# A change to a kernel

A Trainium2 kernel in raw Bass. Each change is traced through the code before it is run; then its result is given, and at the end why.

## The inputs

From the reference program:

~~~python
D_MODEL = 1024
BATCH = 1
SEQ = 256
DEPTH = 2
GRID_W = 64
CTX_LEN = 256
HEAD_DIM = 64
N_Q_HEADS = 12
N_KV_HEADS = 4
Q_PER_KV = N_Q_HEADS // N_KV_HEADS
ATTN_WIDTH = N_Q_HEADS * HEAD_DIM
KV_WIDTH = N_KV_HEADS * HEAD_DIM
N_FOURIER_GROUPS = 4
FOURIER_GROUP_DIM = 64
FOURIER_WIDTH = N_FOURIER_GROUPS * FOURIER_GROUP_DIM
MIX_WIDTH = ATTN_WIDTH + FOURIER_WIDTH
EVEN_IN_WIDTH = ATTN_WIDTH + 2 * KV_WIDTH + FOURIER_WIDTH
EVEN_SPLITS = (ATTN_WIDTH, ATTN_WIDTH + KV_WIDTH, ATTN_WIDTH + 2 * KV_WIDTH)
CONV_WIDTH = D_MODEL
CONV_K = 3
D_FF = 2816
N_EXPERTS = 8
TOP_K = 2
D_EXPERT = 3584
Q_BLOCK = 128
ROPE_THETA = 10000.0
ROPE_AXIS_DIM = HEAD_DIM // 2
NORM_EPS = 1e-6
N_EVEN = (DEPTH + 1) // 2
N_ODD = DEPTH // 2
kernel_name = 'hybrid_fourier_gqa_shortconv_moe_dit'
_drawn_inputs = setup_inputs
def setup_inputs(seed: int = 0) -> dict:
    key = jax.random.key(seed)
    ks = jax.random.split(key, 21)
    D = D_MODEL
    f32 = jnp.float32
    return {
        'x': jax.random.normal(ks[0], (BATCH, SEQ, D), f32),
        'c': jax.random.normal(ks[1], (BATCH, D), f32),
        'ctx': jax.random.normal(ks[2], (BATCH, CTX_LEN, D), f32),
        'c_ctx': jax.random.normal(ks[3], (D,), f32),
        'ada_w': _normal(ks[4], (DEPTH, D, 6 * D), D),
        'ada_b': 0.02 * jax.random.normal(ks[5], (DEPTH, 6 * D), f32),
        'norm_w': 1.0 + 0.05 * jax.random.normal(ks[6], (DEPTH, 4, D), f32),
        'e_w_in': _normal(ks[7], (N_EVEN, D, EVEN_IN_WIDTH), D),
        'e_q_gain': 1.0 + 0.05 * jax.random.normal(ks[8], (N_EVEN, HEAD_DIM), f32),
        'e_k_gain': 1.0 + 0.05 * jax.random.normal(ks[9], (N_EVEN, HEAD_DIM), f32),
        'e_w_out': _normal(ks[10], (N_EVEN, MIX_WIDTH, D), MIX_WIDTH),
        'e_ffn_gate': _normal(ks[11], (N_EVEN, D, D_FF), D),
        'e_ffn_up': _normal(ks[12], (N_EVEN, D, D_FF), D),
        'e_ffn_down': _normal(ks[13], (N_EVEN, D_FF, D), D_FF),
        'o_w_in': _normal(ks[14], (N_ODD, D, 3 * CONV_WIDTH), D),
        'o_conv_w': _normal(ks[15], (N_ODD, CONV_K, CONV_WIDTH), CONV_K),
        'o_w_out': _normal(ks[16], (N_ODD, CONV_WIDTH, D), CONV_WIDTH),
        'o_router': _normal(ks[17], (N_ODD, D, N_EXPERTS), D),
        'o_exp_gate': _normal(ks[18], (N_ODD, N_EXPERTS, D, D_EXPERT), D),
        'o_exp_up': _normal(ks[19], (N_ODD, N_EXPERTS, D, D_EXPERT), D),
        'o_exp_down': _normal(ks[20], (N_ODD, N_EXPERTS, D_EXPERT, D), D_EXPERT),
    }
def setup_inputs(seed=0):
    import zlib
    import numpy as np
    out = dict(_drawn_inputs(seed))
    spreads = {}
    factors = {'e_q_gain': 3.7, 'e_k_gain': 2.891}
    for name, (base, spread) in spreads.items():
        noise = np.random.default_rng([zlib.crc32(name.encode()), seed]).standard_normal(out[name].shape)
        drawn = base * np.exp(spread * noise) if base else spread * noise
        out[name] = jnp.asarray(drawn.astype(out[name].dtype))
    for name, factor in factors.items():
        out[name] = (out[name] * factor).astype(out[name].dtype)
    return out
~~~

## The kernel

This version passes the check below. Parts that the changes do not touch are left out, as marked.

~~~python
from contextlib import ExitStack
import numpy as np
import concourse.bass as bass
from concourse import mybir
P = 128
D = 1024
KD = D // P
SEQ = 256
TB = SEQ // P
CTX = 256
NKB = (SEQ + CTX) // P
HD = 64
# ... lines 13 to 17 left out
D_FF = 2816
NF = D_FF // P
E = 8
DE = 3584
NFE = DE // P
# ... lines 23 to 26 left out
BANK = 512
# ... lines 28 to 89 left out
def build(nc, stream, x_in, ctx_in, vecs, consts, rope, dft, gains, ada_b, norm_w, late, out):
    ctx = ExitStack()
    with ctx:
        def sb(name, shape, dt=F32):
            return ctx.enter_context(nc.sbuf_tensor(name, shape, dt))
        def sem(name):
            return ctx.enter_context(nc.semaphore(name))
# ... lines 97 to 99 left out
        xn = sb("xn", [P, TB, D])
        aT = sb("aT", [P, NFE * SEQ])
        hTe = sb("hTe", [P, KD, SEQ])
        wide_acc = sb("acc", [P, 8 * D])
        acc = wide_acc[:, 0:6 * D]
# ... lines 105 to 119 left out
        ps = ctx.enter_context(nc.psum_tensor("ps", [P, 8, BANK], F32))
# ... lines 121 to 124 left out
        ctx_x = hTe[:, :, :].rearrange("p k t -> p (k t)").rearrange("p (b d) -> p b d", b=TB)
        hTc = acc[:, 4096:6144].rearrange("p (k t) -> p k t", k=KD)
        kT = acc[:, 4096:5120].rearrange("p (j t) -> p j t", j=NKV // 2)
        mod_part = xn[:, :, :].rearrange("p b (h n) -> p (b h) n", h=2)
        qT = hTe[:, 0:PAIRS, :]
        mixT = hT
        q_tok = aT[:, 0:1536].rearrange("p (b n) -> p b n", b=TB)
        k_tok = aT[:, 1536:2560].rearrange("p (b n) -> p b n", b=NKB)
        probs = xn[:, :, :].rearrange("p b (h n) -> p (b h) n", h=2)
        probsT = aT[:, 0:2048].rearrange("p (r n) -> p r n", r=4)
        v_tok = aT[:, 2560:3584].rearrange("p (b n) -> p b n", b=NKB)
        f_tok = aT[:, 3584:4096].rearrange("p (b n) -> p b n", b=TB)
        dftL = aT[:, 4096:5120].rearrange("p (b n) -> p b n", b=TB)
        dftD = aT[:, 5120:5376].rearrange("p (b n) -> p b n", b=2)
        roped = aT[:, 5376:5888]
        rope_t = aT[:, 5888:6400].rearrange("p (w c b n) -> p w c b n", w=2, c=2, b=TB)
        gain_t = aT[:, 6400:6656].rearrange("p (w c n) -> p w c n", w=2, c=2)
        rotated = aT[:, 6656:7168]
        fA = [roped, rotated]
        red_rows = rotated
        gated = hTe[:, 0:4, :]
        gated_e = hT[:, 0:4, :].rearrange("p (r k) t -> p r k t", r=2)
        aT_e = aT[:, :].rearrange("p (u b n) -> p u b n", b=2, n=256)
# ... lines 148 to 153 stand in the diff
        zeros, empties = aT[:, 5632:6656], aT[:, 5632:5664]
        slot_list = acc[:, 4096:4192].rearrange("p (c w) -> p c w", w=2)
        entry = acc[:, 4192:4200].rearrange("p (b j w) -> p b j w", b=TB, w=2)
        ramp = acc[:, 4304:4561]
        selT = acc[:, 4608:5120].rearrange("p (b t) -> p b t", b=2)
        sel = acc[:, 5120:5632].rearrange("p (b s) -> p b s", b=TB)
        before, beats = acc[:, 5632:5760], acc[:, 5760:5888]
        iota, iota1 = ramp[:, 0:SEQ], ramp[:, 1:SEQ + 1]
        duel = acc[:, 2048:2304].rearrange("p (b e h f) -> p b e h f", b=TB, e=E, h=2)
        router_s = acc[:, 5888:5952].rearrange("p (k e) -> p k e", e=E)
        shift_r = acc[:, 5952:6016].rearrange("p (e k) -> p e k", e=E)
        shift_sum, shift_logit = acc[:, 6016:6024], acc[:, 6024:6032]
        junk = hTe[:, :, :].rearrange("p k t -> p (k t)").rearrange("p (b d) -> p b d", b=TB)
        def small(a, n, w):
            return acc[:, 4200 + a:4200 + a + 2 * n].rearrange("p (b e) -> p b e", b=TB)[:, :, 0:w]
        logit, rank, first, second, chosen = (small(16 * i, 8, 8) for i in range(5))
        slot_of = small(80, 8, 8)
        landed = [sem(f"landed{s}") for s in range(RING)]
        landed_odd = [sem(f"landed_odd{s}") for s in range(RING)]
        used = [sem(f"used{s}") for s in range(RING)]
        landed_more = [sem(f"landed_more{h}") for h in range(HOMES - 2 * RING)]
        given_back = [sem(f"given_back{h}") for h in range(HOMES)]
        small_in, x_in_s, ctx_in_s, tables_in = sem("small_in"), sem("x_in"), sem("ctx_in"), sem("tables_in")
        rows_in, bias_in, late_in = sem("rows_in"), sem("bias_in"), sem("late_in")
        acc_zero, tables_ok, psum_zero, eps_ok = sem("acc_zero"), sem("tables_ok"), sem("psum_zero"), sem("eps_ok")
        silu_ok, mod_sums, mod_ok = sem("silu_ok"), sem("mod_sums"), sem("mod_ok")
        dchain, achain, pchain = sem("dve_chain"), sem("act_chain"), sem("pool_chain")
        root, xn_ok, xT_ok, x_ok = sem("root"), sem("xn_ok"), sem("xT_ok"), sem("x_ok")
        hT_act, hT_dve, raw_act, raw_dve = sem("hT_act"), sem("hT_dve"), sem("raw_act"), sem("raw_dve")
        proj, square, ssum, qk_root = sem("proj"), sem("square"), sem("ssum"), sem("qk_root")
        head_ok, v_ok = sem("head_ok"), sem("v_ok")
        kT_ps, kT_ok, fA_ps, fA_ok, qT_ps, qT_ok, f_ps, f_ok = (
            sem(n) for n in ("kT_ps", "kT_ok", "fA_ps", "fA_ok", "qT_ps", "qT_ok", "f_ps", "f_ok"))
        score, negmax, prob, probT_ps, probT_ok, pv, o_ok = (
            sem(n) for n in ("score", "negmax", "prob", "probT_ps", "probT_ok", "pv", "o_ok"))
        y_ps, norm_p, mod_rows, mod_part_ok = (
            sem(n) for n in ("y_ps", "norm_p", "mod_rows", "mod_part_ok"))
        red_ps, red_ok, rows_ok, ada_acc = sem("red_ps"), sem("red_ok"), sem("rows_ok"), sem("ada_acc")
        gu_ps, silu_out, a_ok = sem("gu_ps"), sem("silu_out"), sem("a_ok")
        c_out, z_ok, conv_ps = sem("c_out"), sem("z_ok"), sem("conv_ps")
        logit_ps, exp_in, exp_out, chosen_ok, rank_ps, width_ok = (
            sem(n) for n in ("logit_ps", "exp_in", "exp_out", "chosen_ok", "rank_ps", "width_ok"))
        sel_ok, gather_ps, hTe_act, hTe_dve = (
            sem(n) for n in ("sel_ok", "gather_ps", "hTe_act", "hTe_dve"))
        e_ps, e_silu, e_a, eT_ps, eT_ok, selT_ok, ye_ps, ye_act, ye_dve = (
            sem(n) for n in ("e_ps", "e_silu", "e_a", "eT_ps", "eT_ok", "selT_ok", "ye_ps", "ye_act", "ye_dve"))
# ... lines 200 to 205 stand in the diff
            sem(n) for n in ("returned", "y_zero", "y_back", "y_more_back", "y_both", "comb_part"))
        def slot(what):
            return ring[:, AT[what] % RING, :]
        def wait_landed(eng, what):
            n = AT[what]
            eng.wait_ge(landed[n % RING], 16 * (n // RING + 1))
        def used_up(ins, what):
            ins.then_inc(used[AT[what] % RING], 1)
# ... lines 214 to 224 left out
        def result(width, b):
            if WIDTHS.index(width) < WIDE:
                return y_slot[:, 0, b * BANK:(b + 1) * BANK]
# ... lines 228 to 234 left out
        def part_stat(kind, post, b):
            c = 64 + 2 * (6 * kind + TB * post + b)
# ... lines 237 to 239 left out
        att = sb("att", [P, 3, TB * NQ])
        rt = sb("rt", [P, 8, TB])
        def hcols(i, blk):
            c = sum(HEADS[:blk])
            return hstat[:, i, c:c + HEADS[blk]]
# ... lines 245 to 250 stand in the diff
            sp.dma_start(vec[:, :], vecs).then_inc(small_in, 16)
            sp.dma_start(cst[:, :], consts).then_inc(small_in, 16)
            sp.dma_start(x[:, :, :], x_in.rearrange("(b p) d -> p b d", p=P)).then_inc(x_in_s, 16)
            def load(n, s):
# ... lines 255 to 276 left out
            for p in range(HALVES):
# ... lines 278 to 282 left out
                elif home == 2 * RING:
                    sp.wait_ge(red_ps, 13)
# ... lines 285 to 299 left out
            for b in range(TB):
                for h in range(2):
                    sp.wait_ge(x_ok, 2 * (3 * TB + b) + h + 1)
                    sp.dma_start(out[b * P:(b + 1) * P, h * BANK:(h + 1) * BANK],
                                 x[:, b, h * BANK:(h + 1) * BANK]).then_inc(stored, 16)
            sp.wait_ge(stored, 16 * 2 * TB)
        @block.gpsimd
        def _(pool):
            pool.memset(acc[:, 0:4096], 0.0).then_inc(pchain, 1)
# ... lines 309 to 311 left out
            pool.wait_ge(pchain, 1)
            pool.dma_start(acc[0:1, 0:4096], ada_b[0:1, 2048:6144]).then_inc(bias_in, 16)
            wait_landed(pool, ("mod", 3))
            pool.dma_start(dftL, dft[:, 0:1024].rearrange("p (b n) -> p b n", b=TB)).then_inc(tables_in, 16)
            pool.dma_start(dftD, dft[:, 1024:1280].rearrange("p (b n) -> p b n", b=2)).then_inc(tables_in, 16)
            for i in range(2):
                pool.dma_start(gg[:, i, :], norm_w[2 * i + 1:2 * i + 2, :].to_broadcast([P, D])).then_inc(rows_in, 16)
# ... lines 319 to 327 stand in the diff
            pool.dma_start(slot_table.rearrange("(p r) w -> p (r w)", p=P), empties).then_inc(table_empty, 16)
            pool.wait_ge(table_empty, 16)
            pool.memset(zeros, 0.0).then_inc(pchain, 1)
            pool.wait_ge(pchain, 4)
# ... lines 332 to 337 stand in the diff
            pool.wait_ge(red_ps, 13)
            pool.dma_start(ramp, late[:, 0:257]).then_inc(late_in, 16)
            pool.dma_start(acc[:, 5632:5888], late[:, 257:513]).then_inc(late_in, 16)
            pool.wait_ge(xn_ok, 5 * TB)
            pool.dma_start(rows_store.rearrange("(b p) d -> p b d", p=P), xn[:, :, :]).then_inc(rows_out_s, 16)
# ... lines 343 to 360 left out
            for b, o in enumerate((1, 5)):
# ... lines 362 to 391 left out
        def _(act):
# ... lines 393 to 397 left out
            def rms(src, junk, st, n):
                link(act.activation(junk, src, ACT.Square, accum_out=st[0]))
                act.activation(st[1], st[0], ACT.Sqrt, bias=eps[:, 0:1], scale=1.0 / n).then_inc(root, 1)
# ... lines 401 to 408 left out
            for j in range(4):
                act.activation(hT[:, 2 * j:2 * j + 2, :].rearrange("p k t -> p (k t)"), ps[:, j, :],
                               ACT.Copy).then_inc(raw_act, 1)
            def take_mod(n):
                act.wait_ge(mod_rows, n + 1)
                act.activation(mod_part[:, n, :], ps[:, 4 + n % 2, :], ACT.Copy).then_inc(mod_part_ok, 1)
# ... lines 415 to 429 left out
            def take_queries(j):
                act.activation(qT[:, 2 * j:2 * j + 2, :].rearrange("p k t -> p (k t)"), ps[:, 4 + j, :],
                               ACT.Copy).then_inc(qT_ok, 1)
            for blk in range(8):
# ... lines 434 to 439 left out
                act.activation(dst, ps[:, blk, 0:nh * HD], ACT.Square).then_inc(square, 1)
                if blk < NKB:
                    act.activation(v_tok[:, blk, :], ps[:, blk, 256:512], ACT.Copy).then_inc(v_ok, 1)
                elif blk >= 6:
                    act.activation(f_tok[:, blk % 2, :], ps[:, blk, 256:512], ACT.Copy).then_inc(v_ok, 1)
# ... lines 445 to 447 left out
                if blk == 5:
                    for j in range(NKV // 2):
                        act.wait_ge(kT_ps, j + 1)
                        act.activation(kT[:, j, :], ps[:, j, :], ACT.Copy).then_inc(kT_ok, 1)
# ... lines 452 to 455 left out
            for n in range(TB * NQ + 3):
                m = n - 3
                if m >= 0:
# ... lines 459 to 461 left out
                    act.activation(probsT[:, m % 4, :], ps[:, 4 + m % 2, :], ACT.Copy).then_inc(probT_ok, 1)
                if n < TB * NQ:
# ... lines 464 to 466 left out
                    act.activation(probs[:, n % 4, :], ps[:, n % 4, :], ACT.Exp, bias=att[:, 0, n:n + 1],
                                   accum_out=att[:, 1, n:n + 1]).then_inc(prob, 1)
                if n == 1:
                    act.wait_ge(qT_ps, 2)
                    take_queries(2)
                if n == 4:
                    act.wait_ge(f_ps, 1)
                    act.activation(mixT[:, 6:8, :].rearrange("p k t -> p (k t)"), ps[:, 7, :],
# ... lines 475 to 486 stand in the diff
                st, part = pre_stat(pre, b), part_stat(1, post, b)
                act.wait_ge(x_ok, 2 * (TB * post + b) + 1)
                link(act.activation(xn[:, b, 0:BANK], x[:, b, 0:BANK], ACT.Square, accum_out=part[0]))
                act.activation(part[1], part[0], ACT.Identity, bias=eps[:, 0:1], scale=1.0 / D)
                act.wait_ge(x_ok, 2 * (TB * post + b) + 2)
                links[0] += 1
                act.activation(xn[:, b, BANK:D], x[:, b, BANK:D], ACT.Square, accum_out=st[0]).then_inc(achain, 1)
            def root_x(post, pre, b):
                st, part = pre_stat(pre, b), part_stat(1, post, b)
                act.wait_ge(achain, links[0])
                act.activation(st[1], st[0], ACT.Sqrt, bias=part[1], scale=1.0 / D).then_inc(root, 1)
            def post_pre(post, pre):
                for b in range(TB):
                    rms_y(post, b)
                    squares_x(post, pre, b)
                    root_x(post, pre, b)
                    act.wait_ge(xT_ok, TB * pre + b + 1)
                    if pre == 2 and b == 0:
                        act.wait_ge(red_ok, 3)
                    for k in range(KD // 2):
                        act.activation(hT[:, k, b * P:(b + 1) * P], ps[:, 4 + 2 * b, k * P:(k + 1) * P],
                                       ACT.Identity, bias=ab[:, pre, 1, k:k + 1],
                                       scale=ab[:, pre, 0, k:k + 1]).then_inc(hT_act, 1)
            post_pre(0, 2)
# ... lines 511 to 516 stand in the diff
                if j >= 2:
                    act.wait_ge(z_ok, j - 1)
                act.activation(conv_c[:, j % 2, :], ps[:, 2 * (j % 2), SEQ:2 * SEQ], ACT.Copy).then_inc(c_out, 1)
            for b in range(TB):
                rms_y(2, b)
                squares_x(2, 4, b)
                act.wait_ge(xT_ok, 4 * TB + b + 1)
                act.activation(hT[:, 0:KD // 2, b * P:(b + 1) * P],
                               ps[:, 4 + 2 * b, :].rearrange("p (k t) -> p k t", k=KD // 2),
                               ACT.Copy).then_inc(hT_act, KD // 2)
# ... lines 527 to 529 left out
            def take_gather(count):
                for k in range(KD // 2):
                    if k % 2 == 0:
                        act.wait_ge(gather_ps, count + k // 2 + 1)
                    act.activation(hTe[:, k, :], ps[:, k // 2, (k % 2) * SEQ:(k % 2 + 1) * SEQ], ACT.Identity,
                                   bias=ab[:, 4, 1, k:k + 1], scale=ab[:, 4, 0, k:k + 1]).then_inc(hTe_act, 1)
            for k in range(KD // 2):
                if k % 2 == 0:
                    act.wait_ge(gather_ps, k // 2 + 1)
                act.activation(hTe[:, k, 0:P], ps[:, k // 2, (k % 2) * SEQ:(k % 2) * SEQ + P], ACT.Identity,
# ... lines 540 to 542 left out
            which = act.alloc_register("act_which")
# ... lines 544 to 548 left out
            with act.Fori(0, E) as e:
                act.reg_alu(which, widths, 7, ALU.bitwise_and)
                act.reg_alu(widths, widths, 3, ALU.logical_shift_right)
                def take_turned(u):
                    act.wait_ge(eT_ps, e * GU_UNITS + u + 1)
                    act.activation(aT_e[:, u, :, :].rearrange("p b n -> p (b n)"), ps[:, 6 + u % 2, :],
                                   ACT.Copy).then_inc(eT_ok, 1)
# ... lines 556 to 580 left out
                for b in (1, 0):
                    act.wait_ge(ye_ps, e * 4 + 4 - 2 * b)
                    act.activation(y_slot[:, b, 0:BANK], ps[:, 4 + 2 * b, :], ACT.Copy).then_inc(ye_act, 1)
# ... lines 584 to 611 left out
        def _(dve):
# ... lines 613 to 620 left out
            def norm_rows(src, dst, st):
# ... lines 622 to 624 left out
                dve.tensor_scalar(dst, src, st[2], None, ALU.mult).then_inc(xn_ok, 1)
            dve.wait_ge(x_in_s, 16)
            for b in range(TB):
                norm_rows(x[:, b, :], xn[:, b, :], pre_stat(0, b))
            dve.wait_ge(small_in, 32)
            def shift_scale(h):
                ks = slice(KD // 2 * h, KD // 2 * (h + 1))
                dve.wait_ge(mod_sums, h + 1)
                b0 = vec[:, V_B0:V_B0 + 16].rearrange("p (s k) -> p s k", s=2)[:, :, ks]
                link(dve.tensor_tensor(mods0[:, :, ks, :], ps[:, 6, 0:32].rearrange("p (s k v) -> p s k v", s=2, v=2)[:, :, ks, :],
                                       b0.unsqueeze(3).to_broadcast([P, 2, KD // 2, 2]), ALU.add))
                for v in range(2):
                    dve.tensor_copy(ab[:, v, 1, ks], mods0[:, 0, ks, v])
                    last = dve.scalar_tensor_tensor(out=ab[:, v, 0, ks], in0=mods0[:, 1, ks, v], scalar=1.0,
                                                    in1=vec[:, V_G + ks.start:V_G + ks.stop], op0=ALU.add, op1=ALU.mult)
                    if v == 0:
                        link(last)
                        dve.wait_ge(raw_act, 4)
                        for k in range(ks.start, ks.stop):
                            dve.tensor_scalar(hT[:, k, :], hT[:, k, :], ab[:, 0, 0, k:k + 1], ab[:, 0, 1, k:k + 1],
                                              ALU.mult, ALU.add).then_inc(hT_dve, 1)
# ... lines 646 to 650 left out
            dve.wait_ge(xT_ok, 2 * TB)
            for j in range(4):
                dve.tensor_copy(hTc[:, 2 * j:2 * j + 2, :].rearrange("p k t -> p (k t)"),
                                ps[:, 4 + j, :]).then_inc(raw_dve, 1)
            shift_scale(1)
# ... lines 656 to 663 stand in the diff
                    last = dve.scalar_tensor_tensor(out=dst, in0=slot(what)[:, k * D:(k + 1) * D][:, cols],
                                                    scalar=silu_c[:, 4 * h + k, 0:1], in1=dst,
                                                    op0=ALU.mult, op1=ALU.add)
                    if k < 3 or cols.stop < D:
                        link(last)
                if parts[-1] < 3 or cols.stop < D:
                    return
                used_up(last, what)
# ... lines 672 to 674 left out
            def head_block(blk):
# ... lines 676 to 683 left out
                dve.tensor_reduce(hcols(0, blk), heads, AX, ALU.add).then_inc(ssum, 1)
# ... lines 685 to 695 left out
                for a in range(2):
                    part = dst.rearrange("p (h x a d) -> p h x a d", x=2, a=2, d=16)[:, :, :, 1 - a, :]
# ... lines 698 to 701 left out
                dve.tensor_tensor(dst, roped[:, 0:nh * HD], rotated[:, 0:nh * HD], ALU.add).then_inc(head_ok, 1)
# ... lines 703 to 735 left out
            def gate_half(i, bank):
                half = gg[:, i // 2, (i % 2) * BANK:(i % 2 + 1) * BANK]
                dve.tensor_tensor(half, half, ps[:, bank, :], ALU.mult).then_inc(red_ok, 1)
            def rows_out(bank):
                dve.tensor_copy(red_rows, ps[:, bank, :]).then_inc(rows_ok, 1)
            def factors(pre, bank, g):
                def blocks(a):
                    return a.rearrange("p (r m) -> p r m", m=4)
                src = ps[:, bank, 0:16].rearrange("p (m r) -> p r m", r=4)
                dve.tensor_copy(blocks(ab[:, pre, 1, :]), src[:, 0:2, :])
                dve.scalar_tensor_tensor(out=blocks(ab[:, pre, 0, :]), in0=src[:, 2:4, :], scalar=1.0,
                                         in1=blocks(vec[:, V_G + KD * g:V_G + KD * (g + 1)]), op0=ALU.add,
                                         op1=ALU.mult).then_inc(red_ok, 1)
            dve.wait_ge(rows_in, 32)
            for i in range(2):
                dve.wait_ge(red_ps, i + 1)
# ... lines 752 to 754 left out
            dve.wait_ge(red_ps, 3)
            rows_out(2)
            def attention_factors():
                dve.wait_ge(red_ps, 4)
                factors(2, 2, 1)
# ... lines 760 to 767 stand in the diff
                dve.wait_ge(root, roots[0])
                link(dve.reciprocal(st[2], st[1]))
                for h in range(2):
# ... lines 771 to 778 stand in the diff
                        last_factors()
                    dve.wait_ge(xT_ok, TB * pre + b + 1)
                    for k in range(KD // 2, KD):
                        dve.tensor_scalar(hT[:, k, b * P:(b + 1) * P], ps[:, 5 + 2 * b, (k % 4) * P:(k % 4 + 1) * P],
                                          ab[:, pre, 0, k:k + 1], ab[:, pre, 1, k:k + 1], ALU.mult,
                                          ALU.add).then_inc(hT_dve, 1)
            post_pre(0, 2, attention_factors)
# ... lines 786 to 788 left out
            for j in range(NF):
                dve.wait_ge(silu_out, j + 1)
                dve.tensor_tensor(aT[:, j * SEQ:(j + 1) * SEQ], gated[:, j % 4, :], ps[:, j % 4, SEQ:2 * SEQ],
                                  ALU.mult).then_inc(a_ok, 1)
                if j == 3:
                    for i in range(2):
                        dve.wait_ge(red_ps, 5 + i)
# ... lines 796 to 806 stand in the diff
                dve.wait_ge(c_out, j + 1)
                link(dve.tensor_tensor(conv_in[:, r, 1:SEQ + 1], conv_c[:, r, :], ps[:, 2 * r + 1, 0:SEQ], ALU.mult))
                link(dve.tensor_scalar(conv_s[:, r, :], conv_in[:, r, 0:SEQ], vec[:, V_CONV + j:V_CONV + j + 1],
                                       None, ALU.mult))
                for t in (1, 2):
                    c = V_CONV + KD * t + j
                    link(dve.scalar_tensor_tensor(out=conv_s[:, r, :], in0=conv_in[:, r, t:t + SEQ],
                                                  scalar=vec[:, c:c + 1], in1=conv_s[:, r, :], op0=ALU.mult,
                                                  op1=ALU.add))
                dve.tensor_tensor(aT[:, j * SEQ:(j + 1) * SEQ], conv_s[:, r, :], ps[:, 2 * r, 0:SEQ],
# ... lines 817 to 819 left out
            dve.wait_ge(red_ps, 9)
            rows_out(7)
            dve.wait_ge(rows_in, 64)
            for i in range(4):
                dve.wait_ge(red_ps, 10 + i)
                gate_half(i, i)
            dve.wait_ge(red_ps, 14)
            factors(4, 0, 3)
# ... lines 828 to 832 left out
            dve.tensor_reduce(shift_sum, shift_r, AX, ALU.add).then_inc(router_ok, 1)
# ... lines 834 to 861 left out
            dve.tensor_tensor(rt[:, 3, :], rt[:, 1, :], rt[:, 0, :], ALU.subtract).then_inc(exp_in, 1)
# ... lines 863 to 879 left out
            def take_gather(count):
                for k in range(KD // 2, KD):
                    if k % 2 == 0:
                        dve.wait_ge(gather_ps, count + k // 2 + 1)
                    dve.tensor_scalar(hTe[:, k, :], ps[:, k // 2, (k % 2) * SEQ:(k % 2 + 1) * SEQ],
                                      ab[:, 4, 0, k:k + 1], ab[:, 4, 1, k:k + 1], ALU.mult,
                                      ALU.add).then_inc(hTe_dve, 1)
            for k in range(KD // 2, KD):
                if k % 2 == 0:
                    dve.wait_ge(gather_ps, k // 2 + 1)
                dve.tensor_scalar(hTe[:, k, 0:P], ps[:, k // 2, (k % 2) * SEQ:(k % 2) * SEQ + P],
                                  ab[:, 4, 0, k:k + 1], ab[:, 4, 1, k:k + 1], ALU.mult, ALU.add).then_inc(hTe_dve, 1)
# ... lines 892 to 909 left out
            widths, which, wide, list0, list1 = (
# ... lines 911 to 915 left out
            def weigh():
# ... lines 917 to 926 left out
                dve.wait_ge(lists_in, 16 * sum(P // n for _, n in LAYOUTS))
# ... lines 928 to 932 left out
            with dve.Fori(0, E) as e:
# ... lines 934 to 954 left out
                for b in (1, 0):
                    dve.wait_ge(ye_ps, e * 4 + 3 - 2 * b)
                    dve.tensor_copy(y_slot[:, b, BANK:2 * BANK], ps[:, 5 + 2 * b, :]).then_inc(ye_dve, 1)
# ... lines 958 to 960 left out
        def _(pe):
# ... lines 962 to 994 left out
            def project_in(blk, ks):
                unit = ("win", 0 if blk < 4 else 1 if blk < 6 else 2)
                lhs, lhs_ok = (hTc, hT_act) if blk in (2, 3) else (hT, hT_dve)
# ... lines 998 to 1118 left out
            for i in range(2):
                pe.matmul(ps[:, i, :], ones, acc[:, i * BANK:(i + 1) * BANK], start=True, stop=True).then_inc(red_ps, 1)
            def sum_rows(c, bank, before=None):
# ... lines 1122 to 1126 left out
                last.then_inc(red_ps, 1)
            def columns(bank):
# ... lines 1129 to 1131 left out
                last.then_inc(red_ps, 1)
            def turn(pre, b, before=None):
                if pre < 4:
                    pe.wait_ge(xn_ok, TB * pre + b + 1)
                else:
                    pe.wait_ge(x_ok, 2 * (TB * 2 + b) + 1)
                rows = xn if pre < 4 else x
                for k in range(KD):
                    if pre == 4 and k == KD // 2:
                        pe.wait_ge(x_ok, 2 * (TB * 2 + b) + 2)
                    last = pe.transpose(ps[:, 4 + 2 * b + k // 4, (k % 4) * P:(k % 4 + 1) * P],
                                        rows[:, b, k * P:(k + 1) * P], ident)
                    if k == 0 and before:
                        used_up(last, before)
                last.then_inc(xT_ok, 1)
            def wait_hT(pre, b, k):
                half = KD // 2
                pe.wait_ge(hT_act if k < half else hT_dve, KD + KD * (pre - 2) + half * b + k % half + 1)
            def project(units, per_unit, nblocks, lhs, pre, inserted, lhs_ok=None):
                for b in range(TB):
                    for k in range(nblocks):
                        unit = units[k // per_unit]
                        if b == 0 and k % per_unit == 0:
                            wait_landed(pe, unit)
                        w = slot(unit).rearrange("p (k n) -> p k n", k=per_unit)
                        if (b, k) in inserted:
                            inserted[b, k]()
                        if b == 0 and lhs_ok is not None:
                            pe.wait_ge(lhs_ok, k + 1)
                        for h in (0, 1) if k < nblocks - 4 else (0,):
                            last = pe.matmul(ps[:, 4 + 2 * b + h, :], lhs(k)[:, b * P:(b + 1) * P],
                                             w[:, k % per_unit, h * BANK:(h + 1) * BANK],
                                             start=(k == 0), stop=(k == nblocks - 1))
                        if b == TB - 1 and k % per_unit == per_unit - 1 and k < nblocks - 4:
                            used_up(last, unit)
                    last.then_inc(y_ps, 1)
                    for k in range(nblocks - 4, nblocks):
                        unit = units[k // per_unit]
                        w = slot(unit).rearrange("p (k n) -> p k n", k=per_unit)
                        if b == 1 and k == nblocks - 2:
                            turn(pre, 0)
                        last = pe.matmul(ps[:, 5 + 2 * b, :], lhs(k)[:, b * P:(b + 1) * P], w[:, k % per_unit, BANK:D],
                                         start=(k == 0), stop=(k == nblocks - 1))
                        if b == TB - 1 and k % per_unit == per_unit - 1 and k < nblocks - 1:
                            used_up(last, unit)
                    last.then_inc(y_ps, 1)
# ... lines 1178 to 1182 left out
            def columns_attention():
                pe.wait_ge(rows_ok, 1)
# ... lines 1185 to 1187 left out
            def gu_products(j, t0, t1, before=None):
                w = slot(("gu", j // 2)).rearrange("p (f g k n) -> p f g k n", f=2, g=2, k=KD)
                for g in range(2):
                    for k in range(KD):
                        last = pe.matmul(ps[:, j % 4, g * SEQ + t0:g * SEQ + t1], w[:, j % 2, g, k, :],
                                         hT[:, k, t0:t1], start=(k == 0), stop=(k == KD - 1))
                        if before and (g, k) == (0, 0):
                            used_up(last, before)
# ... lines 1196 to 1199 left out
            for j in range(4):
                if j == 2:
                    wait_landed(pe, ("gu", 1))
                if j == 3:
                    turn(2, 1, ("wout", 1))
# ... lines 1205 to 1209 left out
            for j in range(4, NF):
                if j % 2 == 0:
                    wait_landed(pe, ("gu", j // 2))
                pe.wait_ge(a_ok, j - 3)
                gu_products(j, 0, SEQ, None if j % 2 else ("gu", j // 2 - 1)).then_inc(gu_ps, 1)
                if j == 5:
                    pe.wait_ge(ada_acc, 8)
                    for i in range(2):
                        c = 3 * D + i * BANK
                        pe.matmul(ps[:, 4 + i, :], ones, acc[:, c:c + BANK], start=True, stop=True).then_inc(red_ps, 1)
            pe.wait_ge(ada_acc, 8 + 4)
            sum_rows(0, 7, ("gu", NF // 2 - 1))
            pe.wait_ge(red_ok, 5)
            def columns_ffn():
# ... lines 1224 to 1231 stand in the diff
                w = slot(("owin", i // 4)).rearrange("p (f k n) -> p f k n", f=4, k=KD)
                bank, c = (2 * (j % 2) + 1, 0) if part == 2 else (2 * (j % 2), part * SEQ)
                for k in range(KD):
                    last = pe.matmul(ps[:, bank, c + t0:c + t1], w[:, i % 4, k, :], hT[:, k, t0:t1],
                                     start=(k == 0), stop=(k == KD - 1))
                    if k == 0 and i % 4 == 0 and i >= 8:
                        used_up(last, ("owin", i // 4 - 1))
# ... lines 1239 to 1242 left out
            for i in range(6):
                if i == 3:
                    turn(3, 1, ("down", -(-NF // 4) - 1))
# ... lines 1246 to 1250 left out
            for i in range(3 * KD):
# ... lines 1252 to 1259 left out
                elif i == 3:
                    used_up(last, ("owin", 0))
            pe.wait_ge(ada_acc, 8 + 12)
            sum_rows(3 * D, 7, ("owin", 5))
            def gates_conv():
                pe.wait_ge(z_ok, KD)
                for i in range(4):
                    c = (5 if i >= 2 else 2) * D + (i % 2) * BANK
                    pe.matmul(ps[:, i, :], ones, acc[:, c:c + BANK], start=True, stop=True).then_inc(red_ps, 1)
            def columns_conv():
                pe.wait_ge(rows_ok, 3)
# ... lines 1271 to 1335 left out
            widths, which, pair, at = (pe.alloc_register(f"pe_{n}") for n in ("widths", "which", "pair", "expert"))
# ... lines 1337 to 1363 left out
            def turn(e, width, u, tile):
                pe.wait_ge(e_a, e * GU_UNITS + u + 1)
                if u >= 2:
                    pe.wait_ge(eT_ok, e * GU_UNITS + u - 1)
                for b, (s0, n) in enumerate(BLOCKS[width]):
                    if n == 32 and u % 2 == 0:
                        continue
                    for c in range(0, P, tile):
                        last = pe.matmul(ps[c:c + tile, 6 + u % 2, b * 256:b * 256 + P],
                                         aT_e[:, u, b, c:c + tile], ident, start=True, stop=True)
                last.then_inc(eT_ps, 1)
            def gate_up(e, width):
                for u in range(GU_UNITS):
# ... lines 1377 to 1394 left out
                    for b, (s0, n) in enumerate([] if is_wide(width) else BLOCKS[width]):
# ... lines 1396 to 1398 left out
                        bank = 2 * (u % 2) + b
# ... lines 1400 to 1424 left out
            def down(e, width):
# ... lines 1426 to 1428 left out
                for d in range(NFE // 4):
# ... lines 1430 to 1435 left out
                    for b, h in passes:
# ... lines 1437 to 1440 left out
                        bank = 4 + 2 * b + h if is_wide(width) else 4 + b
# ... lines 1442 to 1476 left out
            def combine(width):
# ... lines 1478 to 1481 left out
                for b, (s0, n) in enumerate(blocks):
                    cols = min(D // (P // n), BANK)
                    for part in range(BANK // cols):
                        if part:
                            pe.wait_ge(comb_part, 4 * part)
                        final = b == len(blocks) - 1 and part == BANK // cols - 1
                        for i in range(4):
# ... lines 1489 to 1495 left out
                            if final:
                                last.then_inc(y_ps, 1)
# ... lines 1498 to 1507 left out
            def enter_first(width):
                with nc.body(f"first{width}", parent=program, valid_engines=on_pe):
                    if is_wide(width):
# ... lines 1511 to 1513 left out
                        gather(slice(P, SEQ)).then_inc(rows_free, 1)
# ... lines 1515 to 1550 left out
def kernel(**inputs):
# ... lines 1552 to 1567 left out
    for n, (kind, *j) in enumerate(ORDER):
# ... lines 1569 to 1573 left out
        elif kind in ("ada0", "ada1"):
            layer = int(kind[3])
# ... lines 1576 to 1638 left out
~~~

## The check

Each version is built for the chip and then run in the instruction-level simulator with its race detector on. The run must end, and the outputs must be finite and agree with the reference within bounds. A version can fail by a data race, a semaphore race, a deadlock, NaN or inf, wrong values, a read of memory that it has not written, or a refusal by the build. The simulator fills memory that was never written with NaN and refuses most reads of bytes that still belong to an earlier tile.

## Change 1, to the kernel above

~~~diff
--- before.py
+++ after.py
@@ -148,6 +148,14 @@
         conv_in = hTe[:, :, :].rearrange("p k t -> p (k t)")[:, 0:2 * (SEQ + 2)].rearrange("p (r n) -> p r n", r=2)
         conv_c = hTe[:, 4:6, :]
         conv_s = hTe[:, 6:8, :]
+        kDown = aT[:, 0:NF * SEQ].rearrange("p (j t) -> p j t", t=SEQ)
+        token_sums = [xn[:, 0, 0:768].rearrange("p (i k t) -> p i k t", i=3, t=P),
+                      hTe[:, :, :].rearrange("p k t -> p (k t)")[:, 0:768].rearrange("p (i k t) -> p i k t", i=3, t=P)]
+        weight_sums = [[acc[:, 3 * D:4 * D].rearrange("p (k n) -> p k n", n=BANK),
+                        acc[:, 4 * D:5 * D].rearrange("p (k n) -> p k n", n=BANK)],
+                       [acc[:, 5 * D:6 * D].rearrange("p (k n) -> p k n", n=BANK),
+                        hTe[:, 4:8, :].rearrange("p k t -> p (k t)").rearrange("p (k n) -> p k n", n=BANK)]]
+        y_other, y_part = xn[:, 1, 0:BANK], xn[:, 1, BANK:D]
         y_sum = xn
         y_more = hTe[:, :, :].rearrange("p k t -> p (k t)").rearrange("p (b d) -> p b d", b=TB)
         y_slot = acc[:, 2048:4096].rearrange("p (b d) -> p b d", b=2)
@@ -200,6 +208,8 @@
         table_empty, entries_ok, table_s, rows_out_s, lists_in, token_at_ok, rows_back = (
             sem(n) for n in ("table_empty", "entries_ok", "table_s", "rows_out", "lists_in", "token_at_ok", "rows_back"))
         stored = sem("stored")
+        raw_done, mixed, sums, part, part_out, u_ok = (
+            sem(n) for n in ("raw_done", "mixed", "sums", "part", "part_out", "u_ok"))
         router_ok, shift_ps, rows_free, hTe_wide, y_sq = (
             sem(n) for n in ("router_ok", "shift_ps", "rows_free", "hTe_wide", "y_sq"))
         returned, y_zero, y_back, y_more_back, y_both, comb_part = (
@@ -245,6 +255,22 @@
         def y_bank(post, b):
             bank = 2 * b + (4 if post < 3 else 0)
             return ps[:, bank:bank + 2, :]
+        def half_order(post, b):
+            return (1, 0) if (post, b) == (1, 1) else (0, 1)
+        def down_tiles(d):
+            n = min(4, NF - 4 * d) // 2
+            return slice(4 * d, 4 * d + n), slice(4 * d + n, 4 * d + 2 * n), n
+        def down_weights(d):
+            w = slot(("down", d)).rearrange("p (k n) -> p k n", k=4)
+            n = down_tiles(d)[2]
+            return w[:, 0:n, 0:BANK], w[:, 0:n, BANK:D], w[:, n:2 * n, 0:BANK], w[:, n:2 * n, BANK:D]
+        def down_tokens(d):
+            k1, k2, n = down_tiles(d)
+            return kDown[:, k1, 0:P], kDown[:, k2, 0:P], kDown[:, k1, P:SEQ], kDown[:, k2, P:SEQ]
+        S1, T1, S2, T2, S4, S3, T3, T4 = range(1, 9)
+        DOWNS = -(-NF // 4)
+        def sums_at(d, which):
+            return 8 * d + which
         block = ctx.enter_context(nc.Block())
         @block.sync
         def _(sp):
@@ -319,9 +345,9 @@
             pool.wait_ge(red_ps, 6)
             pool.wait_ge(score, TB * NQ)
             pool.wait_ge(f_ps, 1)
-            pool.memset(acc[:, :], 0.0).then_inc(pchain, 1)
+            pool.memset(acc[:, 0:3 * D], 0.0).then_inc(pchain, 1)
             pool.wait_ge(pchain, 2)
-            pool.dma_start(acc[0:1, :], ada_b[1:2, :]).then_inc(bias_in, 16)
+            pool.dma_start(acc[0:1, 0:3 * D], ada_b[1:2, 0:3 * D]).then_inc(bias_in, 16)
             pool.wait_ge(head_ok, 8)
             pool.memset(empties, EMPTY).then_inc(pchain, 1)
             pool.wait_ge(pchain, 3)
@@ -332,6 +358,10 @@
             pool.wait_ge(gu_ps, NF)
             pool.dma_start(y_store.rearrange("(p r) d -> p r d", p=P),
                            zeros.unsqueeze(1).to_broadcast([P, SEQ * E // P, D])).then_inc(y_zero, 16)
+            pool.wait_ge(y_ps, 2 * (TB + 1))
+            pool.memset(acc[:, 3 * D:6 * D], 0.0).then_inc(pchain, 1)
+            pool.wait_ge(pchain, 5)
+            pool.dma_start(acc[0:1, 3 * D:6 * D], ada_b[1:2, 3 * D:6 * D]).then_inc(bias_in, 16)
             pool.wait_ge(x_ok, 4 * TB)
             for i in range(2):
                 pool.dma_start(gg[:, i, :], norm_w[4 + 2 * i + 1:4 + 2 * i + 2, :].to_broadcast([P, D])).then_inc(rows_in, 16)
@@ -475,12 +505,13 @@
                                    ACT.Copy).then_inc(f_ok, 1)
             def rms_y(post, b):
                 st, part = post_stat(post, b), part_stat(0, post, b)
+                h0, h1 = half_order(post, b)
                 act.wait_ge(y_ps, 2 * (TB * post + b) + 1)
-                act.activation(junk[:, b, 0:BANK], y_bank(post, b)[:, 0, :], ACT.Square, accum_out=part[0]).then_inc(y_sq, 1)
+                act.activation(red_rows if (post, b) == (1, 0) else junk[:, b, 0:BANK], y_bank(post, b)[:, h0, :], ACT.Square, accum_out=part[0]).then_inc(y_sq, 1)
                 act.wait_ge(y_sq, 2 * (TB * post + b) + 1)
                 act.activation(part[1], part[0], ACT.Identity, bias=eps[:, 0:1], scale=1.0 / D)
                 act.wait_ge(y_ps, 2 * (TB * post + b) + 2)
-                act.activation(junk[:, b, BANK:D], y_bank(post, b)[:, 1, :], ACT.Square, accum_out=st[0]).then_inc(y_sq, 1)
+                act.activation(junk[:, b, BANK:D], y_bank(post, b)[:, h1, :], ACT.Square, accum_out=st[0]).then_inc(y_sq, 1)
                 act.wait_ge(y_sq, 2 * (TB * post + b) + 2)
                 act.activation(st[1], st[0], ACT.Sqrt, bias=part[1], scale=1.0 / D).then_inc(root, 1)
             def squares_x(post, pre, b):
@@ -511,6 +542,8 @@
             for j in range(NF):
                 act.wait_ge(gu_ps, j + 1)
                 act.activation(gated[:, j % 4, :], ps[:, j % 4, 0:SEQ], ACT.Silu).then_inc(silu_out, 1)
+            act.wait_ge(part, 1)
+            act.activation(y_other, ps[:, 6, :], ACT.Copy).then_inc(part_out, 1)
             post_pre(1, 3)
             for j in range(KD):
                 act.wait_ge(conv_ps, j + 1)
@@ -656,8 +689,8 @@
             def ada_unit(layer, s, h, parts=range(4), cols=slice(0, D)):
                 what = (f"ada{layer}", s, h)
                 if parts[0] == 0 and cols.start == 0:
-                    if s == 0 and h == 0:
-                        dve.wait_ge(bias_in, 16 * (layer + 1))
+                    if h == 0 and (layer, s) in ((0, 0), (1, 0), (1, 3)):
+                        dve.wait_ge(bias_in, 16 * (1 + layer + (s == 3)))
                     wait_landed(dve, what)
                 dst = acc[:, s * D:(s + 1) * D][:, cols]
                 for k in parts:
@@ -760,8 +793,8 @@
                 dve.wait_ge(red_ok, 3)
             def add_y(post, b):
                 st = post_stat(post, b)
-                for h in range(2):
-                    dve.wait_ge(y_sq, 2 * (TB * post + b) + h + 1)
+                for n, h in enumerate(half_order(post, b)):
+                    dve.wait_ge(y_sq, 2 * (TB * post + b) + n + 1)
                     cols = slice(h * BANK, (h + 1) * BANK)
                     dve.tensor_tensor(xn[:, b, cols], y_bank(post, b)[:, h, :], gg[:, post % 2, cols], ALU.mult)
                 roots[0] += 1
@@ -771,8 +804,10 @@
                     cols = slice(h * BANK, (h + 1) * BANK)
                     dve.scalar_tensor_tensor(out=x[:, b, cols], in0=xn[:, b, cols], scalar=st[2], in1=x[:, b, cols],
                                              op0=ALU.mult, op1=ALU.add).then_inc(x_ok, 1)
-            def post_pre(post, pre, last_factors=None):
+            def post_pre(post, pre, last_factors=None, between=None):
                 for b in range(TB):
+                    if b and between:
+                        between()
                     add_y(post, b)
                     norm_rows(x[:, b, :], xn[:, b, :], pre_stat(pre, b))
                     if b == 0 and last_factors is not None:
@@ -796,11 +831,59 @@
                         gate_half(2 + i, 4 + i)
                 if j % 2 and ADA1_FROM <= j // 2 < ADA1_FROM + 6:
                     ada_unit(1, *units1[j // 2 - ADA1_FROM])
-            dve.wait_ge(red_ps, 7)
-            rows_out(7)
-            dve.wait_ge(red_ps, 8)
-            factors(3, 0, 2)
-            post_pre(1, 3)
+            def combine_down(d, steps):
+                b11, b12, b21, b22 = down_weights(d)
+                a11, a12, a21, a22 = down_tokens(d)
+                n = down_tiles(d)[2]
+                s1, s2, s4 = (token_sums[d % 2][:, i, 0:n, :] for i in range(3))
+                t1, t2 = (w[:, 0:n, :] for w in weight_sums[d % 2])
+                made = {S1: (s1, a21, a22, ALU.add), T1: (t1, b12, b11, ALU.subtract),
+                        S2: (s2, s1, a11, ALU.subtract), T2: (t2, b22, t1, ALU.subtract),
+                        S4: (s4, a12, s2, ALU.subtract), S3: (a21, a11, a21, ALU.subtract),
+                        T3: (b12, b22, b12, ALU.subtract), T4: (b21, b21, t2, ALU.subtract)}
+                for step in steps:
+                    if step == S1 and d >= 2:
+                        dve.wait_ge(mixed, d - 1)
+                    if step == T1:
+                        wait_landed(dve, ("down", d))
+                    if step in (S2, T2, S4):
+                        dve.wait_ge(sums, sums_at(d, step) - 2)
+                    if step == T4:
+                        dve.wait_ge(raw_done, d + 1)
+                        dve.wait_ge(sums, sums_at(d, T2))
+                    dve.tensor_tensor(*made[step]).then_inc(sums, 1)
+            dve.wait_ge(a_ok, NF)
+            for d in range(DOWNS):
+                combine_down(d, (S1, T1, S2, T2, S4, S3, T3, T4))
+                if d == 0:
+                    dve.wait_ge(red_ps, 7)
+                    rows_out(7)
+                if d == 3:
+                    dve.wait_ge(red_ps, 8)
+                    factors(3, 0, 2)
+            def total(out, in_ps, other):
+                return dve.tensor_tensor(out, in_ps, other, ALU.add)
+            dve.wait_ge(part, 2)
+            dve.wait_ge(part_out, 1)
+            total(y_part, ps[:, 7, :], y_other).then_inc(u_ok, 1)
+            dve.wait_ge(raw_done, DOWNS)
+            total(ps[:, 4, :], ps[:, 4, :], y_other).then_inc(y_ps, 1)
+            dve.wait_ge(part, 3)
+            dve.wait_ge(u_ok, 1)
+            dve.wait_ge(y_ps, 2 * TB + 1)
+            total(y_other, ps[:, 1, :], y_part).then_inc(u_ok, 1)
+            dve.wait_ge(part, 4)
+            dve.wait_ge(u_ok, 2)
+            total(ps[:, 5, :], ps[:, 5, :], y_other).then_inc(y_ps, 1)
+            def second_rows():
+                dve.wait_ge(part, 5)
+                dve.wait_ge(y_ps, 2 * (TB + 1))
+                total(y_other, ps[:, 7, :], y_part).then_inc(u_ok, 1)
+                dve.wait_ge(u_ok, 3)
+                total(ps[:, 7, :], ps[:, 1, :], y_other).then_inc(y_ps, 1)
+                dve.wait_ge(part, 6)
+                total(ps[:, 6, :], ps[:, 6, :], y_other).then_inc(y_ps, 1)
+            post_pre(1, 3, between=second_rows)
             link(dve.memset(conv_in, 0.0))
             for j in range(KD):
                 r = j % 2
@@ -1224,8 +1307,67 @@
                 pe.wait_ge(rows_ok, 2)
                 pe.wait_ge(a_ok, NF)
                 columns(0)
-            project([("down", j) for j in range(-(-NF // 4))], 4, NF, lambda k: aT[:, k * SEQ:(k + 1) * SEQ], 3,
-                    {(1, 0): columns_ffn}, a_ok)
+            def product(bank, lhs, w, d):
+                n = down_tiles(d)[2]
+                for k in range(n):
+                    last = pe.matmul(ps[:, bank, :], lhs[:, k, :], w[:, k, :], start=(d == 0 and k == 0),
+                                     stop=(d == DOWNS - 1 and k == n - 1))
+                return last
+            def raw(d):
+                b11, _, b21, _ = down_weights(d)
+                a11, a12, _, _ = down_tokens(d)
+                wait_landed(pe, ("down", d))
+                pe.wait_ge(a_ok, min(4 * d + 4, NF))
+                one = product(6, a11, b11, d)
+                two = product(4, a12, b21, d)
+                if d == DOWNS - 1:
+                    one.then_inc(part, 1)
+                two.then_inc(raw_done, 1)
+            def six(d):
+                if d == 0:
+                    pe.wait_ge(rows_ok, 2)
+                pe.wait_ge(sums, sums_at(d, T2))
+                return product(7, token_sums[d % 2][:, 1], weight_sums[d % 2][1], d)
+            def five(d):
+                if d == 0:
+                    pe.wait_ge(a_ok, NF)
+                return product(1, token_sums[d % 2][:, 0], weight_sums[d % 2][0], d)
+            def three(d):
+                pe.wait_ge(sums, sums_at(d, S4))
+                return product(5, token_sums[d % 2][:, 2], down_weights(d)[3], d)
+            def mix(d):
+                six(d)
+                five(d)
+                three(d).then_inc(mixed, 1)
+            def seven(d):
+                pe.wait_ge(sums, sums_at(d, T3))
+                return product(7, down_tokens(d)[2], down_weights(d)[1], d)
+            def four(d):
+                pe.wait_ge(sums, sums_at(d, T4))
+                return product(6, down_tokens(d)[3], down_weights(d)[2], d)
+            tail = DOWNS - 2
+            raw(0)
+            for d in range(tail):
+                raw(d + 1)
+                mix(d)
+                if d == 2:
+                    columns_ffn()
+            raw(tail + 1)
+            six(tail)
+            six(tail + 1).then_inc(part, 1)
+            five(tail)
+            five(tail + 1).then_inc(part, 1)
+            three(tail)
+            three(tail + 1).then_inc(part, 1)
+            pe.wait_ge(u_ok, 1)
+            for d in range(tail):
+                seven(d)
+                used_up(four(d), ("down", d))
+            seven(tail)
+            turn(3, 0)
+            seven(tail + 1).then_inc(part, 1)
+            used_up(four(tail), ("down", tail))
+            four(tail + 1).then_inc(part, 1)
             pe.wait_ge(red_ok, 6)
             def conv_products(i, t0, t1):
                 j, part = i // 3, i % 3
~~~

### Trace

1. The diff in order.
   - Views: `kDown` is aT 0:5632. `token_sums` lie in xn[:,0,0:768] and hTe flat 0:768. `weight_sums` lie in acc 3D:6D and hTe flat 1024:2048. `y_other` and `y_part` are the halves of xn[:,1].
   - Semaphores: `raw_done, mixed, sums, part, part_out, u_ok`.
   - Helpers: `half_order`, `down_*`, `sums_at`.
   - Pool: the layer-1 bias fill is split at 3D, and the second half waits for `y_ps` 6.
   - ACT: `rms_y` takes its halves in order, with `red_rows` as junk for (1,0), and one copy of bank 6 to `y_other` is added.
   - DVE: bias waits, ordered halves in `add_y`, a `between` hook, `combine_down`, and totals on banks 1, 4, 5, 6 and 7.
   - PE: seven products replace `project`, in banks 1, 4, 5, 6 and 7.

2. Is the algebra right? S1=a21+a22, S2=S1-a11, S4=a12-S2, S3=a11-a21, T1=b12-b11, T2=b22-T1, T3=b22-b12, T4=b21-T2. This is Winograd's form with T4 negated.
   - Bank 6 holds P1 and bank 4 holds P2. Bank 7 holds P6, bank 1 P5 and bank 5 P3.
   - `seven(0)` and `four(0)` have `start=(d == 0 and k == 0)`, so banks 7 and 6 restart with P7 and -P4.
   - y_part=P1+P6. Bank 4=P2+P1. y_other=P5+y_part. Bank 5=P3+y_other.
   - In `second_rows`, y_other=P7+y_part, bank 7=P5+y_other and bank 6=-P4+y_other. All four blocks match the product.

3. Tile counts: DOWNS=6. `down_tiles(4)` gives n=2, and `down_tiles(5)` gives min(4,2)//2=1, tiles 20 and 21. That covers NF=22. For d=5 the weight slices are 0:1 and 1:2, which is consistent.

4. `sums` order.
   - For d=0, S2 waits 1, T2 waits 2, S4 waits 3, and T4 waits 4 plus `raw_done` 1.
   - For d=2, S1 waits `mixed` 1 (mix(0)). For d=5 it waits `mixed` 4, which mix(3) supplies.
   - `six` waits 8d+4, `three` 8d+5, `seven` 8d+7 and `four` 8d+8.
   - The in-place T4 overwrites b21 only after `raw(d)` completed. S3 overwrites a21, which only `seven` reads on PE, and that comes later. These hazards close.

5. Is a scratch region still live? DVE writes `token_sums[1]` over `gated` after its own reads, with `a_ok` at NF. The layer-0 gate rows in acc 3D:4D were read before `red_ps` 6, which DVE waited for. Pool zeroes 3D:6D after `y_ps` 6, which follows `part` 4, hence every `six` and `five`. `bias_in` reaches 32 and then 48, as `ada_unit` expects for s=0 and s=3. The printed `pchain` count reaches 5 at the new memset.

6. Junk of (1,0): `y_ps` 5 can come while `five(5)` still reads hTe 0:128, so the junk goes to aT 6656:7168. `columns_ffn` has read those rows, and DVE waited for its `red_ps` 8. The second half writes hTe 512:1024 after `part` 4. The lines close this.

7. Operands: each `total` has one PSUM input and one SBUF input, fp32, which the Trainium skill's PSUM page allows for VectorE (at most one tensor input from PSUM).

8. Cycle check. PE waits `u_ok` 1, and DVE gives it after `part` 2 and `part_out` 1. `turn(3, 0)` waits xn_ok 7, and DVE reaches that with `part` 4 and ACT's sums, before `second_rows`. DVE then waits `xT_ok` 7, which the turn gives, and later `part` 5 and 6, which PE gives without DVE's help. No printed cycle exists. All six down units are held before the first `used_up(four(0))`, so at least six slots are needed. RING and ORDER are left out, so this stays open.

9. Banks 6 and 7 at their restart: `u_ok` 1 follows DVE's read of bank 7 and ACT's `part_out`, so `seven(0)` and `four(0)` are ordered. `six(0)` waits `rows_ok` 2 for bank 7. `five(0)` waits `a_ok` NF for bank 1. Inside `second_rows`, `part` 5 precedes the bank 7 read and `part` 6 the bank 6 read. These close.

10. Bank 1 has a second reader: `total(ps[:, 7, :], ps[:, 1, :], y_other).then_inc(y_ps, 1)` in `second_rows`. Who writes bank 1 next? PE, in `conv_products`: `bank, c = (2 * (j % 2) + 1, 0) if part == 2`. For i=2, j=0 and part=2, so the bank is 1 from column 0. The loop is `for i in range(6)`, with `turn(3, 1, ...)` only at i==3, so i=0, 1, 2 are issued before that turn.

11. What orders the i=2 matmuls after that read?
   - `pe.wait_ge(red_ok, 6)` is met by `factors(3, 0, 2)` at d==3, long before.
   - The first token block of hT comes from ACT's and DVE's b=0 trip. DVE issues those `hT_dve` increments before the b=1 trip calls `between()`, so they say nothing of `second_rows`.
   - ACT's `hT_act` for b=0 likewise precedes `rms_y(1, 1)`.
   - `turn(3, 1)` waits xn_ok 8, which does follow `second_rows`, but stands after i=2.
   - `y_ps` 7 is the increment on this very read. ACT waits for it, and no printed PE line does.
   - Weight landings depend on slot use, not on these totals.

12. Lines 1239-1242 and 1246-1250 are left out. They belong to the old code, in which the down projection used banks 4 to 7 only. Banks 0 to 3 were covered then by `a_ok` and `red_ok`, so nothing there needed a wait on a late bank 1 read. The new lines add no wait between `four(tail + 1).then_inc(part, 1)` and the conv products.

13. Overlap in time: after `part` 5 DVE runs one total, waits `u_ok` 3, then runs the bank 1 read. PE runs three matmuls of `four`, then sixteen for i=0 and 1, then bank 1. The read may well finish first, so values may come out right. The order is still enforced by nothing, and the PSUM page says the engines must be semaphore-guarded by bank and quadrant. A race detector compares order, not luck.

14. Weighing: algebra, in-place sums, junk regions and bias halves close. The open fault is PE's conv i=2 write of bank 1 against DVE's last read of P5, present on every schedule as an unordered pair. The slot count is a lesser unknown, which would give a hang. The forecast is a data race on PSUM bank 1.

Verdict before the run: it fails with a data race (chance of passing: 25 in 100).

### Result

The version failed with a data race.

~~~text
PsumBankConflict: PSUM bank conflict (core 0): PE WRITE(ps) and the earlier DVE READ(ps) both use PSUM bank 1, partitions 0-31, and nothing orders them: the earlier instruction is DVE instruction #347 and engine PE is only synchronized with DVE instructions through #345.
Prior Instruction I-2089 : DVE TensorTensor wait:S[u_ok]>=3 out=[dt.float32@ps_set+3584:[[4096, 128], [1, 512]]] in=[dt.float32@ps_set+512:[[4096, 128], [1, 512]], dt.float32@xn_set+1024:[[2048, 128], [1, 512]]] op=AluOpType.add  update:S[y_ps]++1
Current Instruction I-3830 :  PE Matmult out=[dt.float32@ps_set+512:[[4096, 128], [1, 128]]] in=[dt.float32@hT_set:[[2048, 128], [1, 128]], dt.float32@ring_set+22528:[[28672, 128], [1, 128]]] start_tensor_calc=True stop_tensor_calc=False tile_size=(128, 128) tile_position=(0, 0) 
~~~

## Trying a fix

Steps 10 and 11 found it. PE's I-3830 is the i=2 product on bank 1 (offset 512); DVE's #347, I-2089, is the `ps[:, 1, :]` read in `second_rows`. PE knows DVE only through #345. A wait for that read's own increment, `y_ps` 7, is missing.

~~~diff
--- before.py
+++ after.py
@@ -1384,4 +1384,6 @@
                 wait_hT(3, 0, k)
             for i in range(6):
+                if i == 2:
+                    pe.wait_ge(y_ps, 2 * (TB + 1) + 1)
                 if i == 3:
                     turn(3, 1, ("down", -(-NF // 4) - 1))
~~~

Four `y_ps` increments belong to layer 0 and two to the first rows, so 7 is the increment on the bank 1 read. DVE needs `part` 5 and `xT_ok` 7 for it, and PE gives both before i=2, so no cycle arises. Increment 8 follows 7 on DVE, which keeps the count safe. Later bank 1 writes inherit the order. The remaining risk is a second fault behind this one, in left-out conv lines or slot counts. Chance of passing: 81 in 100.

The patched version passed the check.

The run confirms that the wait on `y_ps` 7 orders the bank 1 read before the i=2 product and that no second fault or deadlock stood behind it; the patched version was not run on a chip. The patch cures the fault and keeps the change. It gives up only the overlap of i=2 with that read; i=0 and i=1 stay free. "Four `y_ps` increments belong to layer 0" is false: they belong to post 0, and post 1 is layer 0 too.

## Why change 1 failed

The deciding rule is in the Trainium skill's PSUM page: two engines must be semaphore-guarded by bank and quadrant, and the hardware neither arbitrates nor stalls. Before the change, `a_ok` and `red_ok` covered bank 1, because the down projection left it idle. A chip could raise `PSUM_COLLISION`, or PE could overwrite P5 before it is read. Whether the two overlap in time there is not run.

The trace in hindsight. The forecast was right. Step 10 found the second reader of bank 1 and the i=2 writer; step 11 decided the case by testing each wait PE holds before `turn(3, 1)`.

Step 8 left the slot count open. The message closes it: a ring row is 28672 elements and a slot of four D-wide pieces is 4096, so there are 7 slots for the six down units. The pass of the patched version also excludes a deadlock. Steps 11 and 12 rested partly on left-out lines around the conv loop, and the first result confirms that none of them orders the pair. Step 13's three `four` matmuls and sixteen conv matmuls recount correctly.

To carry over. When a rewritten product moves into a PSUM bank that the old phase left idle, list the next phase's first write to that bank and check that something PE has already waited for follows the last read or write of that bank by each other engine. A transpose that supplies the wait protects only the writes issued after it.
